# A change to a kernel

A Trainium2 kernel in Tile. Each change is traced through the code before it is run; then its result is given, and at the end why.

## The inputs

From the reference program:

~~~python
D_MODEL = 1024
BATCH = 1
SEQ = 512
DEPTH = 1
EPS = 1e-6
GLA_HEADS = 4
GLA_HDK = 48
GLA_HDV = 96
GLA_DK = GLA_HEADS * GLA_HDK
GLA_DV = GLA_HEADS * GLA_HDV
GLA_LR = 16
GLA_TAU = 16.0
GLA_CHUNK = 64
SB_HEADS = 6
SB_HD = 64
SB_W = SB_HEADS * SB_HD
SB_BLOCK = 128
POOL_WINDOWS = (2, 4, 8, 16)
POOL_GROUPS = 4
POOL_GC = 64
POOL_W = POOL_GROUPS * POOL_GC
POOL_MAX = 16
D_MIX = GLA_DV + SB_W + POOL_W
PROJ_SIZES = (GLA_DK, GLA_DK, GLA_DV, GLA_DV, GLA_LR, SB_W, SB_W, SB_W, POOL_W)
D_PROJ = GLA_DK * 2 + GLA_DV * 2 + GLA_LR + SB_W * 3 + POOL_W
MOE_GROUPS = 4
MOE_EPG = 8
N_EXPERTS = MOE_GROUPS * MOE_EPG
MOE_TOPK = 2
D_EXPERT = 256
PLE_DIM = 256
kernel_name = "hybrid_gla_stickbreak_pool_hmoe"
_drawn_inputs = setup_inputs
def setup_inputs(seed: int = 0) -> dict:
    key = jax.random.key(seed)
    ks = jax.random.split(key, 24)
    L, D = DEPTH, D_MODEL
    nrm = lambda k, shape, s: jax.random.normal(k, shape, jnp.float32) * s
    gain = lambda k, shape: 1.0 + 0.02 * jax.random.normal(k, shape, jnp.float32)
    return {
        "x": nrm(ks[0], (BATCH, SEQ, D), 1.0),
        "p": nrm(ks[1], (DEPTH, BATCH, SEQ, PLE_DIM), 1.0),
        "norm1_g": gain(ks[2], (L, D)),
        "w_in": nrm(ks[3], (L, D, D_PROJ), D ** -0.5),
        "gla_w_lr2": nrm(ks[4], (L, GLA_LR, GLA_DK), GLA_LR ** -0.5),
        "gla_b_lr": nrm(ks[5], (L, GLA_DK), 0.1),
        "gla_norm_g": gain(ks[6], (L, GLA_HDV)),
        "pool_w": nrm(ks[7], (L, POOL_GROUPS, POOL_GC, POOL_GC), POOL_GC ** -0.5),
        "pool_scale": gain(ks[8], (L, POOL_W)),
        "w_out": nrm(ks[9], (L, D_MIX, D), D_MIX ** -0.5),
        "norm2_g": gain(ks[10], (L, D)),
        "router_group_w": nrm(ks[11], (L, D, MOE_GROUPS), D ** -0.5),
        "router_group_b": nrm(ks[12], (L, MOE_GROUPS), 0.01),
        "router_exp_w": nrm(ks[13], (L, D, N_EXPERTS), D ** -0.5),
        "router_exp_b": nrm(ks[14], (L, N_EXPERTS), 0.01),
        "exp_w_gate": nrm(ks[15], (L, N_EXPERTS, D, D_EXPERT), D ** -0.5),
        "exp_w_up": nrm(ks[16], (L, N_EXPERTS, D, D_EXPERT), D ** -0.5),
        "exp_w_down": nrm(ks[17], (L, N_EXPERTS, D_EXPERT, D), D_EXPERT ** -0.5),
        "ple_norm_g": gain(ks[18], (L, D)),
        "ple_gate_w": nrm(ks[19], (L, D, D), D ** -0.5),
        "ple_gate_b": nrm(ks[20], (L, D), 0.01),
        "ple_proj_w": nrm(ks[21], (L, PLE_DIM, D), PLE_DIM ** -0.5),
        "final_norm_g": gain(ks[22], (D,)),
    }
def setup_inputs(seed=0):
    import zlib
    import numpy as np
    out = dict(_drawn_inputs(seed))
    spreads = {}
    factors = {'gla_norm_g': 14.157,
     'pool_scale': 11.63,
     'router_group_b': 8.0,
     'router_exp_b': 18.707,
     'ple_norm_g': 64.0,
     'ple_gate_b': 64.0,
     'final_norm_g': 8.01,
     'norm2_g': 4.388}
    for name, (base, spread) in spreads.items():
        noise = np.random.default_rng([zlib.crc32(name.encode()), seed]).standard_normal(out[name].shape)
        drawn = base * np.exp(spread * noise) if base else spread * noise
        out[name] = __import__('jax').numpy.asarray(drawn.astype(out[name].dtype))
    for name, factor in factors.items():
        out[name] = (out[name] * factor).astype(out[name].dtype)
    return out
~~~

## The kernel

This version passes the check below. Parts that the changes do not touch are left out, as marked.

~~~python
from contextlib import ExitStack, nullcontext
import concourse.bass as bass
import concourse.tile as tile
from concourse import mybir
from concourse._compat import with_exitstack
F32 = mybir.dt.float32
F32R = mybir.dt.float32r
BF = mybir.dt.bfloat16
I32 = mybir.dt.int32
U32 = mybir.dt.uint32
U8 = mybir.dt.uint8
AF = mybir.ActivationFunctionType
ALU = mybir.AluOpType
PSUM = bass.MemoryType.PSUM
P = 128
S = 512
D = 1024
NT = S // P
KC = D // P
EPS = 1e-6
NWP = 5
WO_EARLY = (4, 5, 6, 7)
WO_LATE = (3, 0, 1, 2)
W_IN = (384, 400, 384, 384, 256, 384, 384)
FILL = (8, 3, 0, 1, 0, 1, 0, 1, 0, 1, 1, 1, 4, 2, 2, 2, 9)
WORK = {4: (0, 3, 1), 5: (0, 3, 1), 6: (0, 3, 1), 7: (0, 3, 1), 8: (0, 1, 1),
        9: (1, 3, 1), 10: (1, 3, 1), 11: (1, 3, 1), 12: (0, 2, 1), 13: (1, 4, 1), 14: (1, 4, 1), 15: (1, 4, 1)}
AHEAD = 3
NR, NL = 4, 9
CLEAR = (7, 8, 9, 10)
CAP = 64
def bcast(ap, parts=P):
    return bass.AP(tensor=ap.tensor, offset=ap.offset, ap=[[0, parts]] + [list(a) for a in ap.ap])
class Banks:
    USES = {"pj": (0, 1, 2), "z": (3, 4, 5, 6), "po": (7,),
            "pe": (0, 1, 2), "gu": (0, 1), "dn": (2, 3), "sc": (4, 5), "s4": (4, 5, 2, 3), "pg": (0, 1, 2, 3),
            "xt": (6,), "ht": (7,), "dp": (2, 3), "z3": (4, 5, 6)}
    def __init__(self, pool):
        self.pool, self.n = pool, {}
    def __call__(self, name, use):
        i = self.n[use] = self.n.get(use, -1) + 1
        banks = self.USES[use]
        return self.pool.tile([P, 512], F32, name=name, tag=f"b{banks[i % len(banks)]}")
def rsqrt_cols(nc, pool, ms, n, tag, K):
    r = pool.tile([P, n], F32, name=tag, tag=tag, bufs=2)
    nc.gpsimd.tensor_tensor(r, ms, K["mhalf"][:, :n], ALU.pow)
    return r
def split(nc, h, l, src):
    nc.scalar.activation(h, src, AF.Copy)
    nc.vector.tensor_tensor(l, src, h.bitcast(F32), ALU.subtract)
def out_proj(nc, K, mixh, mixl, hf, t, ks):
# ... lines 52 to 54 left out
    for i, k in enumerate(ks):
        for a, b in ((mixh, 0), (mixh, 1), (mixl, 0)):
            nc.tensor.matmul(p, a[k][:, ts_], K["wo"][k][:, b, hs], start=(n == 0), stop=(n == 3 * len(ks) - 1))
            n += 1
        if i < len(ks) - 1:
            yield
    y = K["h1"][t][:, hs]
    nc.vector.tensor_tensor(y, y, p, ALU.add)
    yield
def mixers(ctx, tc, A, K, dbg):
    nc = tc.nc
    V, SC, PE, G = nc.vector, nc.scalar, nc.tensor, nc.gpsimd
    ident, mix, ps = K["ident"], K["mix"], K["ps"]
    sv = mix.tile([P, NT, 512], F32, name="sv", tag="m0")[:, :, :384]
    chunk = {}
    for i, js in ((3, (2, 3)), (1, (4, 5)), (2, (6, 7))):
        m = mix.tile([P, len(js), 2, S], F32R, name="mx", tag=f"m{i}")
# ... lines 72 to 76 left out
    pp = pctx.enter_context(tc.tile_pool(name="proj", bufs=1, side="left"))
    gectx = ExitStack()
    ge = gectx.enter_context(tc.tile_pool(name="ge", bufs=1, side="right"))
    gqT = ge.tile([P, 2, S], F32, name="gqT")
    gkT = ge.tile([P, 2, S], F32, name="gkT")
    gv = ge.tile([P, NT, 384], F32, name="gv")
    gs = ge.tile([P, NT, 384], F32, name="gs")
    sp = ge.tile([P, NT, 256], F32, name="sp")
    ntri = ge.tile([P, P], F32R, name="ntri")
    nones = ge.tile([P, P], F32R, name="nones")
    cum = ge.tile([P, P], F32R, name="cum")
    mask = ge.tile([P, 64], F32, name="mask")
    wlr2 = ge.tile([P, 256], F32, name="wlr2")
    wpool = ge.tile([P, 2, P], F32, name="wpool")
    pcol = ge.tile([P, 5], F32, name="pcol")
    pcorr = ge.tile([P, 2, 16], F32, name="pcorr")
    gng = ge.tile([P, 384], F32, name="gng")
    sbctx = ExitStack()
    sb = sbctx.enter_context(tc.tile_pool(name="sb", bufs=1, side="right"))
    half = lambda name: sb.tile([P, 16 + S], F32, name=name, tag="half", bufs=4)
    sqk = {}
    skl = K["eu"].tile([P, 3, S], F32R, name="skl", tag="u7")
    en = [0]
    def e_tile():
        n, en[0] = en[0] % 6, en[0] + 1
        return (gs, gv)[n // 3].rearrange("p t n -> p (t n)")[:, 512 * (n % 3):512 * (n % 3) + 512]
    def pj():
        return ps("pj", "pj")
    def pz():
        return ps("z", "z")
    xh = [pp.tile([P, S], F32R, name=f"xh{i}") for i in range(KC)]
    xl = [pp.tile([P, S], F32R, name=f"xl{i}") for i in range(KC)]
    g1 = pp.tile([P, KC], F32, name="g1")
    nc.scalar.dma_start(g1, A["norm1_g"])
    wp = []
    zeros = K["eu"].tile([P, 2048], F32, name="zero", tag="u6")
    G.memset(zeros[:, 256:], 0.0)
    def load_w(upto):
        with tc.high_priority() if len(wp) > 3 else nullcontext():
            while len(wp) < min(upto, 28):
                j, k0 = len(wp) // 4, 2 * (len(wp) % 4)
                raw = pp.tile([P, 2, 400], F32, name="wraw", tag="wraw", bufs=3)[:, :, :W_IN[j]]
                got = nc.sync.dma_start(raw, A["w_in"][j][:, k0:k0 + 2, :W_IN[j]])
                if len(wp) in CLEAR:
                    n = 256 * CLEAR.index(len(wp))
                    with tc.issue_after(got.ins):
                        nc.sync.dma_start(K["yd"][n:n + 256, :].rearrange("(p a) n -> p (a n)", a=2), zeros)
                w = pp.tile([P, 2, 2, 400], F32R, name="wp", tag="wp", bufs=NWP)[:, :, :, :W_IN[j]]
                split(nc, w[:, 0], w[:, 1], raw)
                wp.append(w)
    def piece(j, k):
        load_w(4 * j + k // 2 + NWP)
        w = wp[4 * j + k // 2]
        return w[:, 0, k % 2], w[:, 1, k % 2]
    xr = []
    for k in range(KC):
        tag, n = ("half", 4) if k < 7 else ("a", 2)
        xr.append(e_tile() if k < 3 else sb.tile([P, S], F32, name="xr", tag=tag, bufs=n))
# ... lines 135 to 144 left out
    with tc.issue_after(ld.ins):
        nc.sync.dma_start(ident, A["ident"])
        tri = sb.tile([P, 1280], F32, name="tri", tag="tl", bufs=2)[:, :256]
# ... lines 148 to 154 left out
    onec = pp.tile([P, 1], F32, name="onec")
    V.memset(onec, 1.0)
    ms = pp.tile([P, NT], F32, name="ms")
    rs = pp.tile([P, NT], F32, name="rs")
    R = pp.tile([P, S], F32, name="R")
    def warm(n):
        V.memset(zeros[:, :256], 0.0)
        z = zeros.bitcast(BF)[:, :512]
        p = pj()
        for _ in range(n):
            PE.matmul(p, z[:, :P], z, start=True, stop=True)
    def rms_cols():
        pm = ps("pm", "po")
        for t in range(NT):
            PE.matmul(pm[:, t:t + 1], xr[0][:, t * P:(t + 1) * P], onec, start=True, stop=True)
        V.tensor_scalar(ms, pm[:, :NT], 1.0 / D, EPS, ALU.mult, ALU.add)
        G.tensor_tensor(rs, ms, K["mhalf"][:, :NT], ALU.pow)
    def rms_row():
        pr = ps("pr", "po")
        for t in range(NT):
            PE.transpose(pr[:, t * P:(t + 1) * P], rs[:, t:t + 1].to_broadcast([P, P]), ident)
        SC.activation(R, pr, AF.Copy)
    def proj_T(j, blocks, at={}):
# ... lines 178 to 186 left out
        def rest():
            for (_, out, scale), q in zip(blocks, p):
                if isinstance(out, list):
                    for i, o in enumerate(out):
                        V.tensor_tensor(o, q[64 * i:64 * i + 64], R[64 * i:64 * i + 64], ALU.mult)
                elif scale is None:
                    V.tensor_tensor(out, q, R, ALU.mult)
                else:
                    V.scalar_tensor_tensor(out, q, scale, R, ALU.mult, ALU.mult)
        return rest
    def proj_tok(j, out, at={}, lr=None):
# ... lines 198 to 211 left out
    def sb_head(h, out):
# ... lines 213 to 215 left out
        th = sb.tile([P, 1280], F32R, name="th", tag="th", bufs=2)
        tl = sb.tile([P, 1280], F32R, name="tl", tag="tl", bufs=2)
        a = out[i0] = sb.tile([P, 1280], F32, name="a", tag="a", bufs=2)
        below = None
        def parts(o, n, t):
            V.tensor_copy(th[:, o:o + n], t[:, :n])
            V.tensor_tensor(tl[:, o:o + n], t[:, :n], th[:, o:o + n].bitcast(F32), ALU.subtract)
# ... lines 223 to 277 left out
    def pool_mix(c, u):
        w = [sb.tile([P, 1280], F32, name="pw", tag=("a", "tl")[c], bufs=2)[:, :16 + S] for _ in range(2)]
        cur = u
        steps = (1, 2) if c == 0 else (1, 2, 4, 8)
        for i, d in enumerate(steps):
            nxt = w[i % 2]
            lo = 64 if i == len(steps) - 1 else 0
            if lo:
                V.tensor_copy(nxt[:64, :], cur[:64, :])
# ... lines 287 to 296 left out
    def log_sigmoid(out, x, tmp):
        SC.activation(tmp, x, AF.Abs)
        SC.activation(tmp, tmp, AF.Exp, scale=-1.0)
        SC.activation(tmp, tmp, AF.Ln, bias=1.0)
        V.scalar_tensor_tensor(out, x, 0.0, tmp, ALU.min, ALU.subtract)
    def gate_decay():
        for t in range(NT):
            p = pz()[:, :256]
            r = slice(32 * t, 32 * t + 32)
            PE.matmul(p, lrT[r], wlr2[r], start=True, stop=True)
            log_sigmoid(sp[:, t], p, e_tile()[:, :256])
    def gate_silu(t):
        tmp, sig = (gl.tile([P, 384], F32, name=n, tag=n, bufs=2) for n in ("tmp", "sig"))
        log_sigmoid(sig, gs[:, t, :], tmp)
        SC.activation(sig, sig, AF.Exp)
        G.tensor_tensor(gs[:, t, :], gs[:, t, :], gng, ALU.mult)
        G.tensor_tensor(gs[:, t, :], gs[:, t, :], sig, ALU.mult)
    def qk(j, *which, at={}):
        src = [half("sq")[:, :S] for _ in which]
        out = proj_T(j, [(i, x, 0.125 if kind == "q" else None) for x, (i, kind, c) in zip(src, which)], at)
        def rest():
            out()
            for x, (i, kind, c) in zip(src, which):
                if c not in sqk:
                    sqk[c] = K["eu"].tile([P, 4, S], F32R, name="sqk", tag=f"u{4 + c}")
# ... lines 322 to 332 left out
        return rest
    with tc.manual_schedule(engines={mybir.EngineType.PE}):
        warm(9)
        rest = qk(0, (0, "q", 0), (1, "k", 0), (2, "q", 1), at={7: rms_cols})
# ... lines 337 to 366 left out
    for k in WO_EARLY:
        w = K["wo"][k] = K["eu"].tile([P, 2, D], F32R, name="wo", tag=f"u{k}")
        for hf in range(2):
            raw = pp.tile([P, 2, 400], F32, name="wraw", tag="wraw", bufs=3).rearrange("p k n -> p (k n)")[:, :512]
# ... lines 371 to 375 left out
    hp = ctx.enter_context(tc.tile_pool(name="hp", bufs=1, side="left"))
    K["hp"] = hp
    hh = [hp.tile([P, 2, D], F32, name=f"h1_{j}", tag=f"h{j}") for j in range(2)]
# ... lines 379 to 382 left out
    def fill(n):
        for _ in range(n):
            next(parts, None)
    gctx = ExitStack()
    gl = gctx.enter_context(tc.tile_pool(name="gl", bufs=1, side="right"))
    E1 = gl.tile([P, 2, S], F32, name="E1")
    spl, sph = (gl.tile([P, NT, 256], F32R, name="sp2", tag=tag) for tag in ("E2", "E3"))
    kot = sp
    spf = sp.rearrange("p t n -> p (t n)")
    att = [gl.tile([P, NT, 64], F32, name=f"att{h}") for h in range(4)]
    ST = mix.tile([P, 2, 7, 96], F32, name="ST", tag="m0")
    o = gv
    oms = gl.tile([P, NT, 4], F32, name="oms")
# ... lines 396 to 398 left out
    for t in range(NT):
        SC.activation(sph[:, t], sp[:, t], AF.Copy)
        V.tensor_tensor(spl[:, t], sp[:, t], sph[:, t].bitcast(F32), ALU.subtract)
    chunks = lambda a: a.rearrange("p (n s) -> p n s", s=64)
    hv = lambda a: a.rearrange("p (h v) -> p h v", h=4)
    pe = ExitStack()
    pe.enter_context(tc.manual_schedule(engines={mybir.EngineType.PE}))
    cums = []
    for c in range(2):
# ... lines 408 to 412 left out
    E2, E3 = (gl.tile([P, 2, S], F32, name=tag, tag=tag) for tag in ("E2", "E3"))
# ... lines 414 to 457 left out
    def heads(t):
# ... lines 459 to 477 left out
        V.tensor_tensor(o[:, t], gs[:, t], o[:, t], ALU.mult)
    def finish(t):
        p = ps("pt", "z")
        for c in range(3):
            PE.transpose(p[:, c * P:(c + 1) * P], o[:, t, c * P:(c + 1) * P], ident)
        pv = p[:, :384].rearrange("p (c n) -> p c n", c=3)
        ts_ = slice(t * P, (t + 1) * P)
        SC.activation(m[:, :, 0, ts_], pv[:, :2], AF.Copy)
        SC.activation(mixh[2][:, ts_], pv[:, 2], AF.Copy)
        V.tensor_tensor(m[:, :, 1, ts_], pv[:, :2], m[:, :, 0, ts_].bitcast(F32), ALU.subtract)
        V.tensor_tensor(mixl[2][:, ts_], pv[:, 2], mixh[2][:, ts_].bitcast(F32), ALU.subtract)
# ... lines 489 to 491 left out
    m = mix.tile([P, 2, 2, S], F32R, name="mx", tag="m0")
    for j in range(2):
        mixh[j], mixl[j] = m[:, j, 0], m[:, j, 1]
    for t in range(NT):
        finish(t)
        fill(FILL[13 + t])
    pe.close()
# ... lines 499 to 505 left out
def body(tc, A, out, dbg=None, stage=9):
    nc = tc.nc
    G = nc.gpsimd
    with ExitStack() as ctx:
        K = {}
        per = ctx.enter_context(tc.tile_pool(name="per", bufs=1, side="left"))
        K["mix"] = ctx.enter_context(tc.tile_pool(name="mix", bufs=1, side="right"))
        K["ident"] = per.tile([P, P], F32, name="ident")
        K["mhalf"] = per.tile([P, 16], F32, name="mhalf")
        G.memset(K["mhalf"], -0.5)
        K["eu"] = ctx.enter_context(tc.tile_pool(name="eu", bufs=1, side="left"))
        K["ps"] = Banks(ctx.enter_context(tc.tile_pool(name="ps", bufs=1, space=PSUM)))
        nc.scalar.preload_act_table_set("natural_log_exp_and_others")
        K["dram"] = ctx.enter_context(tc.tile_pool(name="dram", bufs=1, space=bass.MemoryType.DRAM))
        K["yd"] = K["dram"].tile([2 * S, D], F32, name="yd")
# ... lines 521 to 523 left out
def ffn(ctx, tc, A, K, mixh, mixl, out, dbg, stage):
    nc = tc.nc
    V, SC, PE, G = nc.vector, nc.scalar, nc.tensor, nc.gpsimd
    AX = mybir.AxisListType.X
    ident, mix = K["ident"], K["mix"]
    dram, yd = K["dram"], K["yd"]
    ul = ctx.enter_context(tc.tile_pool(name="ul", bufs=1, side="left"))
    cw = ctx.enter_context(tc.tile_pool(name="cw", bufs=1, side="left"))
    mw = ctx.enter_context(tc.tile_pool(name="mw", bufs=1, side="left"))
    ur = ctx.enter_context(tc.tile_pool(name="ur", bufs=1, side="right"))
    h1 = K["h1"]
    ring = [(ul, f"u{i}") for i in range(3, NL)] + [(K["eu"], f"u{k}") for k in WO_EARLY]
    ring += [(ul, "u2")] + [(ur, f"u{i}") for i in range(NR)]
    raw_slots = ring[NL - 4], (ul, "u2")
    wo_slots = [(ul, "u0"), (ul, "u1"), (mix, "m1"), (mix, "m2")]
    ring += wo_slots[:2]
    slot_of = {}
    def unit(dt, shape, slot=None):
        slot = slot or ring.pop(0)
        u = slot[0].tile(shape, dt, name="unit", tag=slot[1])
        slot_of[id(u)] = slot, u
        return u
    def free(*us):
        ring.extend(slot_of[id(u)][0] for u in us)
    def big(n, dt=F32, shape=(P, D)):
        return mw.tile(list(shape), dt, name="big", tag=f"big{n}")
    def xt_half(hf, dt=F32):
        return mw.tile([P, 4, P], dt, name="xT", tag=f"xT{hf}")
    order = ExitStack()
    order.enter_context(tc.manual_schedule(engines={mybir.EngineType.SP}))
    g2c = cw.tile([P, KC], F32, name="g2c")
    rw = cw.tile([P, KC, 36], F32, name="rw", tag="rw")
    rb = mw.tile([P, 36], F32, name="rb")
    cm = cw.tile([P, 3, P], BF, name="cm")
    io = cw.tile([P, 104], F32, name="io")
    g3c = cw.tile([P, KC], F32, name="g3c")
    stri, ones, identb = cm[:, 0], cm[:, 1], cm[:, 2]
    iota32, iota64 = io[:, 0:32], io[:, 32:96]
    cmf = cw.tile([P, 576], F32, name="cmf", tag="cmf")[:, :384]
    ps = K["ps"]
    wo = K["wo"]
    def load_wo():
        raws = [unit(F32, [P, 2, D], slot) for slot in raw_slots]
        for i, k in enumerate(WO_LATE):
            raw = raws[i // 2][:, i % 2]
            nc.sync.dma_start(raw, A["w_out"][k])
            wo[k] = unit(F32R, [P, 2, D], wo_slots[i])
            SC.activation(wo[k][:, 0], raw, AF.Copy)
            (V if i >= 2 else G).tensor_tensor(wo[k][:, 1], raw, wo[k][:, 0].bitcast(F32), ALU.subtract)
    def part(hf, t, ks):
        for _ in out_proj(nc, K, mixh, mixl, hf, t, ks):
            pass
    slab, loads = {}, []
    def load_units(m=96):
        while ring and m and len(slab) < 96:
            n, m = len(slab), m - 1
            n = n - n % 6 + (0, 3, 1, 4, 2, 5)[n % 6]
            slab[n] = unit(F32, [P, 2048])
            loads.append(nc.sync.dma_start(slab[n], A["w_exp"][n // 3, n % 3]).ins)
            if len(loads) > AHEAD:
                tc.add_manual_dep(loads[-1], loads[-1 - AHEAD].name,
                                  mybir.DependencyInfo(mybir.DependencyClass.Sync, mybir.DependencyReason.DATA))
    load_wo()
    load_units(6)
# ... lines 588 to 597 left out
    hd = dram.tile([S, D], F32, name="hd")
    Ab = mw.tile([P, NT, 40], BF, name="Ab")
    pre = mw.tile([P, NT, 4], F32, name="pre")
    pr_ = cw.tile([P, 576], F32, name="pr", tag="cmf")
# ... lines 602 to 604 left out
    gp = mw.tile([P, NT, 8], F32, name="gp")
    V.memset(gp, -3.0e38)
    def small(name, n, dt=F32, bufs=2):
        return mw.tile([P, n], dt, name=name, tag=name, bufs=bufs)
    def zt(name):
        return ps(name, "z")
    rt_in, rt_r = {}, {}
    def route_in(t, hf):
# ... lines 613 to 621 left out
        junk = mw.tile([P, 512], BF, name="junk", tag="hidT")
# ... lines 623 to 625 left out
    def logits(t, hf):
        ms2, hT, pl = rt_in[t]
        for k in range(4 * hf, 4 * hf + 4):
            PE.matmul(pl[:, :36], hT[hf][:, k % 4], rw[:, k], start=(k == 0), stop=(k == KC - 1))
# ... lines 630 to 669 left out
    def position(t):
        pp = ps("pp", "z3" if t > 1 else "z")
        for j in range(t):
            PE.matmul(pp[:, :36], ones, Ab[:, j, :36], start=(j == 0), stop=False)
        PE.matmul(pp[:, :36], stri, Ab[:, t, :36], start=(t == 0), stop=True)
        V.scalar_tensor_tensor(posA[:, t], Ab[:, t, :32], -1024.0, pp[:, :32], ALU.mult, ALU.add)
        SC.activation(pre[:, t], pp[:, 32:36], AF.Copy)
    def rms_parts(t):
        d = small("rp", 1)
        a = rt_r[t]
        for c in range(10, 13):
            V.tensor_copy(Rt[:, t, :, c:c + 1], a[:, None, :].to_broadcast([P, 16, 1]))
            if c < 12:
                V.tensor_tensor(d, a, Rt[:, t, 0, c:c + 1], ALU.subtract)
                a = d
    def weights(t, g8, e8, id2, c0):
# ... lines 686 to 700 left out
        V.scalar_tensor_tensor(cw, c0, wk[:, 0:1], c1, ALU.mult, ALU.add)
        rt = lambda i: Rt[:, t, :, 2 * i:2 * i + 2]
        pe = lambda a: a.rearrange("p (i e) -> p i e", e=2)
        V.tensor_copy(rt(0), pe(cw))
        V.tensor_tensor(pe(c0), pe(cw), rt(0), ALU.subtract)
# ... lines 706 to 708 left out
    halves = [(t, hf) for t in range(NT) for hf in range(2)]
    def run(steps, n=99):
        for _ in range(n):
            if next(steps, 0) == 0:
                return False
        return True
    with tc.manual_schedule(engines={mybir.EngineType.PE}):
        for hf in range(2):
            part(hf, 0, WO_LATE[:2])
        for n in range(len(halves) - 1):
            part(halves[n][1], halves[n][0], WO_LATE[2:] if n < 2 else WO_LATE)
            if n >= 2:
# ... lines 721 to 723 left out
            if n >= 2:
                t, hf = halves[n - 2]
                if hf:
                    run(route(t))
                    rms_parts(t)
                    load_units(2)
                    if t > 0:
                        position(t - 1)
                        run(weights(t - 1, *chosen[t - 1]))
                elif t > 1:
                    position(t - 1)
                    run(weights(t - 1, *chosen[t - 1]))
        with tc.manual_schedule(engines={mybir.EngineType.DVE}):
            last_part = out_proj(nc, K, mixh, mixl, 1, NT - 1, WO_LATE)
            run(last_part, 2)
            logits(NT - 2, 1)
            steps = [route(t) for t in (NT - 2, NT - 1)]
            run(steps[0], 7)
            run(last_part)
        ring.extend(((mix, "m3"), (mix, "m1"), (mix, "m2")))
        for hf in range(2):
            route_in(NT - 1, hf)
# ... lines 746 to 753 left out
    SL = mw.tile([P, 4, 14], F32, name="SL")
    wsl = mw.tile([P, 16], F32, name="wsl")
    rsl = mw.tile([P, 16], F32, name="rslot")
    idx = mw.tile([P, 16], I32, name="idx")
    idy = mw.tile([P, 16], I32, name="idy")
    xg2 = mix.tile([P, 2, D], F32, name="xg", tag="m0")
# ... lines 760 to 762 left out
    def slot_sums(i, c0, c1):
        p = ps("sl", "ht")
        for t in range(NT):
            PE.matmul(p[:, c0:c1], Dm[i][:, t].rearrange("p e s -> p (e s)"), Rt[:, t, i, c0:c1], start=(t == 0), stop=(t == NT - 1))
        V.tensor_copy(SL[:, i % 4, c0:c1], p[:, c0:c1])
    def one_hot(i, t):
        if t == 0:
            Dm[i] = mw.tile([P, NT, 2, 64], BF, name="Dm", tag="Dm")
        V.tensor_tensor(Dm[i][:, t], iota64[:, None, :].to_broadcast([P, 2, 64]),
                        posA[:, t, 2 * i:2 * i + 2, None].to_broadcast([P, 2, 64]), ALU.is_equal)
    def fetch(i):
        slot_sums(i, 6 if i < 2 else 0, 8 if i < 2 else 14 if i == 15 else 13)
        V.scalar_tensor_tensor(idx[:, i:i + 1], SL[:, i % 4, 6:7], 1024.0, SL[:, i % 4, 7:8], ALU.add, ALU.add)
        G.indirect_dma_start(out=xg[i % 2], out_offset=None, in_=hd,
                             in_offset=bass.IndirectOffsetOnAxis(ap=idx[:, i:i + 1], axis=0),
                             bounds_check=S - 1, oob_is_err=False)
    def slots_of(i):
        for t in range(NT):
            one_hot(i, t)
        fetch(i)
    def slot_weights(i):
        if i < 2:
            slot_sums(i, 0, 13)
        no = small("no", 1)
        V.tensor_tensor(no, SL[:, i % 4, 6:7], SL[:, i % 4, 7:8], ALU.add)
        for e in range(2):
            r = slice(64 * e, 64 * e + 64)
            V.tensor_reduce(wsl[r, i:i + 1], SL[r, i % 4, :6].rearrange("p (c e) -> p e c", e=2)[:, e], AX, ALU.add)
            V.scalar_tensor_tensor(idy[r, i:i + 1], SL[r, i % 4, 8 + e:9 + e], 1024.0, no[r], ALU.add, ALU.add)
        r, w = rsl[:, i:i + 1], wsl[:, i:i + 1]
        V.tensor_reduce(r, SL[:, i % 4, 10:13], AX, ALU.add)
        V.scalar_tensor_tensor(w, r, r, w, ALU.mult, ALU.mult)
    def one_hot_0(t):
        V.tensor_tensor(hot[:, t].rearrange("p (e s) -> p e s", e=2), iota64[:, None, :].to_broadcast([P, 2, 64]),
                        posA[:, t, 0:2, None].to_broadcast([P, 2, 64]), ALU.is_equal)
    x0 = []
    def spread(t):
        if t == 0:
            x0.extend(ps("x0", "dp") for _ in range(2))
        for c in range(KC):
            PE.matmul(x0[c // 4][:, c % 4 * P:(c % 4 + 1) * P], h1[t][:, c * P:(c + 1) * P], hot[:, t],
                      start=(t == 0 and c % 4 == 0), stop=(t == NT - 1), skip_group_check=True)
    def gather_T(i, hf):
        xTs[i, hf] = xt_half(hf)
        if i == 0:
            p = x0[hf]
        else:
            p = ps("xt", "dn" if hf else "xt")
            for k in range(4):
                PE.transpose(p[:, k * P:(k + 1) * P], xg[i % 2][:, (4 * hf + k) * P:(4 * hf + k + 1) * P], ident)
        V.tensor_tensor(xTs[i, hf], p.rearrange("p (a b) -> p a b", a=4),
                        g2c[:, 4 * hf:4 * hf + 4, None].to_broadcast([P, 4, P]), ALU.mult)
    hid_, out_, DTs = {}, {}, {}
    def gate_up(i, between):
        w = [[slab[6 * i + 3 * e + j] for j in range(3)] for e in range(2)]
        gu = ps("gu", "gu")
        for k in range(KC):
# ... lines 820 to 824 left out
        sg, hid = mw.tile([P, 256], F32, name="sg", tag="hidT"), cw.tile([P, 256], F32, name="hid", tag="rw")
# ... lines 826 to 831 left out
    def down(i, behind=lambda n: None):
        w, hid = hid_[i]
        pT = ps("ht", "ht")[:, :256].rearrange("p (f n) -> p f n", f=2)
        hT = mw.tile([P, 2, P], F32, name="hidT", tag="hidT")
# ... lines 836 to 842 left out
        for hf in range(2):
# ... lines 844 to 858 left out
        if i < 15:
            G.indirect_dma_start(out=yd, out_offset=bass.IndirectOffsetOnAxis(ap=idy[:, i:i + 1], axis=0), in_=o, in_offset=None,
                                 bounds_check=2 * S - 1, oob_is_err=False)
    order.enter_context(tc.manual_schedule(engines={mybir.EngineType.PE}))
    load_units(1)
    with tc.manual_schedule(engines={mybir.EngineType.DVE}):
        run(steps[0])
        for t in (0, 1):
            one_hot_0(t)
        logits(NT - 1, 1)
        run(steps[1], 3)
        position(NT - 2)
        spread(0)
        run(steps[1], 2)
        one_hot_0(NT - 2)
        spread(1)
        run(steps[1])
        for t in (NT - 2, NT - 1):
            rms_parts(t)
# ... lines 878 to 883 left out
        for hf in range(2):
            gather_T(0, hf)
        one_hot(1, NT - 1)
    ring.extend(((K["hp"], "h0"), (K["hp"], "h1")))
    load_units()
    def first():
        with tc.manual_schedule(engines={mybir.EngineType.DVE}):
            fetch(1)
            steps = [weights(t, *chosen[t]) for t in (NT - 2, NT - 1)]
            for w in steps:
                run(w, 1)
            for w in steps:
                run(w)
        with tc.issue_after(K["exp"].ins):
            SC.preload_act_table_set("sigmoid_and_others")
    perm_d = dram.tile([S, 1], I32, name="perm")
    perm, perm2 = (mw.tile([P, NT], I32, name=n) for n in ("perm1", "perm2"))
    off = mw.tile([P, 4], F32, name="off")
    def ranks():
        po = ps("of", "sc")
# ... lines 904 to 918 left out
    def rows_of(dst, src, ix, n):
        G.indirect_dma_start(out=dst, out_offset=None, in_=src, in_offset=bass.IndirectOffsetOnAxis(ap=ix, axis=0),
                             bounds_check=n - 1, oob_is_err=False)
    pl, eo = {}, []
    def ple_load():
        pl["p"], pl["w"] = unit(F32, [P, 2, D]), unit(F32, [P, 2, D])
        nc.sync.dma_start(pl["w"], A["ple_proj_w"])
        for t in range(NT):
            rows_of(pl["p"][:, 0, t * 256:t * 256 + 256], A["p"], perm[:, t:t + 1], S)
    def ple_steps(pT, n):
        for j in range(8):
            t, hf = j // 2, j % 2
            p = ps("pe", "sc")
            for c in range(0, 512, n):
                for k in range(2):
                    m = hf * 512 + c
                    PE.matmul(p[:, c:c + n], pT(t, k), pl["w"][:, k, m:m + n], start=(k == 0), stop=(k == 1))
                    if c + n == 512 and k:
                        SC.activation(eo[t // 2][:, t % 2, hf * 512:hf * 512 + 512], p, AF.Copy)
                    yield
    def ple_work():
        a, b = pl["p"][:, 0], pl["p"][:, 1]
        for j in range(2):
            p = ps("xt", "xt")
            for c in range(4):
                PE.transpose(p[:, c * P:(c + 1) * P], a[:, (4 * j + c) * P:(4 * j + c + 1) * P], ident)
            SC.activation(b[:, 512 * j:512 * j + 512], p, AF.Copy)
            yield
        yield from ple_steps(lambda t, k: b[:, (2 * t + k) * P:(2 * t + k + 1) * P], 512)
    gr, rows_ = [], []
    hs_, ys, T = {}, {}, {}
    def gate_load(j):
        gr.append(unit(F32, [P, 2, D]))
        nc.sync.dma_start(gr[j], A["ple_gate_w"][:, 2 * j:2 * j + 2])
    def rows_load():
        rows_.append(unit(F32, [P, 2, D]))
        nc.sync.dma_start(rows_[0][:, 0], bcast(A["ple_gate_b"]))
        nc.sync.dma_start(rows_[0][:, 1], bcast(A["final_norm_g"]))
        K["h3"] = unit(F32, [P, 4, 512])
    def load_h(j):
        u = unit(F32, [P, 2, D])
        for n in range(2):
            hs_[2 * j + n] = u[:, n]
            rows_of(u[:, n], hd, perm[:, 2 * j + n:2 * j + n + 1], S)
    def load_y(t):
        if t not in ys:
            ys[t] = unit(F32, [P, 2, D])
        for r, ix in enumerate((perm, perm2)):
            rows_of(ys[t][:, r], yd, ix[:, t:t + 1], 2 * S)
    def begin(t):
        T[t] = dict(h=hs_[t], x=unit(F32, [P, 2, D], slot_of[id(ys[t])][0]), e=eo[t // 2][:, t % 2], n=t)
    def add_y(t, rs=(0, 1)):
        for r in rs:
            V.tensor_tensor(hs_[t], hs_[t], ys[t][:, r], ALU.add)
    def mean_sq(ms, m):
        if ms is None:
            ms = small("msq", 1)
            V.tensor_scalar(ms, m, 1.0 / D, EPS, ALU.mult, ALU.add)
        else:
            V.scalar_tensor_tensor(ms, m, 1.0 / D, ms, ALU.mult, ALU.add)
        return ms
    def turn(q, hf):
        p = ps("xt", "xt")
        for k in range(4):
            PE.transpose(p[:, k * P:(k + 1) * P], q["h"][:, (4 * hf + k) * P:(4 * hf + k + 1) * P], ident)
        V.tensor_tensor(q["x"][:, 0, hf * 512:hf * 512 + 512].rearrange("p (a b) -> p a b", a=4),
                        p.rearrange("p (a b) -> p a b", a=4),
                        g3c[:, 4 * hf:4 * hf + 4, None].to_broadcast([P, 4, P]), ALU.mult)
    def rms(q):
        m2 = small("pm", 2)
        for hf in range(2):
            hs = slice(hf * 512, hf * 512 + 512)
            SC.activation(q["x"][:, 1, hs], q["h"][:, hs], AF.Square, accum_out=m2[:, hf:hf + 1])
        ms = mean_sq(mean_sq(None, m2[:, 0:1]), m2[:, 1:2])
        q["r"] = rsqrt_cols(nc, mw, ms, 1, "rsp", K)
    def prep(q):
        for hf in range(2):
            turn(q, hf)
        rms(q)
    def finish(q, store, pieces, bank):
        m, ms, ot = small("lm", 4), None, q["x"][:, 1]
        for j, (c0, n) in enumerate(pieces):
            hs = slice(c0, c0 + n)
            p = ps("pg", bank)[:, :n]
            for k in range(KC):
                PE.matmul(p, q["x"][:, 0, k * P:k * P + P], gr[k // 2][:, k % 2, hs], start=(k == 0), stop=(k == KC - 1))
                if k < KC - 1:
                    yield
            g = K["h3"][:, 2 * (q["n"] % 2) + c0 // 512, c0 % 512:c0 % 512 + n]
            V.scalar_tensor_tensor(g, p, q["r"], rows_[0][:, 0, hs], ALU.mult, ALU.add)
            SC.activation(g, g, AF.Sigmoid)
            V.tensor_tensor(g, g, q["e"][:, hs], ALU.mult)
            V.tensor_tensor(g, g, q["h"][:, hs], ALU.add)
            SC.activation(ot[:, hs], g, AF.Square, accum_out=m[:, j:j + 1])
            V.tensor_tensor(ot[:, hs], g, rows_[0][:, 1, hs], ALU.mult)
            ms = mean_sq(ms, m[:, j:j + 1])
            if j < len(pieces) - 1:
                yield
        r = rsqrt_cols(nc, mw, ms, 1, "rsl", K)
        SC.activation(ot[:, :384], ot[:, :384], AF.Copy, scale=r)
        V.tensor_scalar(ot[:, 384:], ot[:, 384:], r, None, ALU.mult)
        store(q, ot)
        yield
    def by_group(q, ot):
        G.indirect_dma_start(out=out, out_offset=bass.IndirectOffsetOnAxis(ap=perm[:, q["n"]:q["n"] + 1], axis=0), in_=ot, in_offset=None,
                             bounds_check=S - 1, oob_is_err=False)
    def tile_work(t):
        add_y(t)
        begin(t)
        for hf in range(2):
            turn(T[t], hf)
            yield
        rms(T[t])
        yield from finish(T[t], by_group, ((0, 512), (512, 512)), "sc")
    def all_work():
        yield from ple_work()
        free(pl["p"], pl["w"])
        for t in range(2):
            yield from tile_work(t)
    work = all_work()
    DT = {}
    def last_slots():
        ra = small("ra", 4)
        V.tensor_scalar(ra, iota32[:, :4], -64.0, SL[:, 15 % 4, 13:14], ALU.mult, ALU.add)
        V.tensor_scalar(ra, ra, -1025.0, None, ALU.add)
        d = xt_half(0, F32R)
        V.tensor_tensor(d.rearrange("p a (b s) -> p (a b) s", b=2)[:, :4], iota64[:, None, :].to_broadcast([P, 4, 64]),
                        ra[:, :, None].to_broadcast([P, 4, 64]), ALU.is_equal)
        DT.update({2: d[:, 0], 3: d[:, 1]})
    def scatter(t, hf):
        sc = ps("sc", "sc")
        for q in range(2):
            PE.matmul(sc, DT[t], out_[15][hf][q], start=(q == 0), stop=(q == 1))
        y = hs_[t][:, 512 * hf:512 * hf + 512]
        V.tensor_tensor(y, y, sc, ALU.add)
    ov = {}
    def beyond():
        cws = mw.tile([P, NT, 32], F32, name="cws", tag="Dm")
        cwe = cws.rearrange("p t (i e) -> p t i e", e=2)
        V.tensor_tensor(cwe, Rt[:, :, :, 0:2], Rt[:, :, :, 2:4], ALU.add)
        V.tensor_tensor(cwe, cwe, Rt[:, :, :, 4:6], ALU.add)
        V.scalar_tensor_tensor(cws, posA, CAP - 1024.0, cws, ALU.is_ge, ALU.mult)
        om, omx = mw.tile([P, 1], BF, name="om"), small("omx", 4)
        V.tensor_reduce(omx[:, 0:1], cws, mybir.AxisListType.XY, ALU.max)
        V.tensor_scalar(omx[:, 1:2], off[:, 2:3], float(P), None, ALU.is_lt)
        V.tensor_scalar(omx[:, 2:3], off[:, 3:4], 2.0 * P, None, ALU.is_lt)
        V.tensor_reduce(omx[:, 3:4], omx[:, :3], AX, ALU.max)
        V.tensor_scalar(om, omx[:, 3:4], 0.0, None, ALU.is_gt)
        ov.update(cws=cws, om=om)
    def count_beyond():
        on = ov["on"] = mw.tile([1, 1], I32, name="on")
        po = ps("pov", "xt")
        PE.matmul(po[:1, :1], ov["om"], ones[:, :1], start=True, stop=True)
        V.tensor_copy(on, po[:1, :1])
    def between(i):
        n = WORK.get(i, (0, 0, 0))[1]
        def go(k):
            if i == 0 and k == 0:
                first()
            if i == 1 and k == 6:
                ranks()
            if k == (0 if i else KC - 1) and i + 2 < 16:
                slots_of(i + 2)
            if k == 4 and i < 2:
                for t in range(NT):
                    one_hot(i, t)
            if k == (2 if i > 1 else 6):
                slot_weights(i)
            if k in (1, 3, 5, 6)[:n]:
                run(work, 1)
            if i in (8, 12) and k == 6:
                load_y(i // 4 - 2)
            if i == 15 and k == 2:
                beyond()
            if i == 15 and k == 5:
                last_slots()
        return go
    ends = ExitStack()
    for i in range(16):
        if i == 14:
            ends.enter_context(tc.manual_schedule(engines={mybir.EngineType.Activation, mybir.EngineType.DVE}))
        ahead, _, behind = WORK.get(i, (0, 0, 0))
        run(work, ahead)
        gate_up(i, between(i))
        free(*(slab[6 * i + n] for n in (0, 3, 1, 4)))
        if i == 15:
            break
        if i == 2:
            ple_load()
        if i == 3:
            eo += [unit(F32, [P, 2, D]) for _ in range(2)]
        if i == 5:
            for j in range(4):
                gate_load(j)
        if i == 7:
            rows_load()
            load_h(0)
        if i in (7, 11):
            ys[i // 4 - 1] = unit(F32, [P, 2, D])
        if i == 13:
            load_h(1)
        load_units()
        gather_T(i + 1, 1)
        run(work, behind)
        down(i, lambda n: gather_T(i + 1, 0))
        free(slab[6 * i + 2], slab[6 * i + 5])
        if i == 14:
            for t in (2, 3):
                load_y(t)
        load_units()
    run(work, WORK[15][2])
    def behind_down(n):
        if n < 2:
            add_y(2, (n,))
            run(work, 1)
    down(15, behind_down)
    for t in (2, 3):
        if t == 3:
            add_y(3)
        begin(t)
        for hf in range(2):
            scatter(t, hf)
        if t == 2:
            prep(T[2])
            count_beyond()
    run(work)
    steps = finish(T[2], by_group, ((0, 512), (512, 512)), "pg")
    run(steps, 10)
    prep(T[3])
    run(steps)
    run(finish(T[3], by_group, ((0, 512), (512, 256), (768, 256)), "pg"))
    free(slab[92], slab[95], *(T[t]["x"] for t in range(NT)))
    ends.close()
    order.close()
    n_over = nc.values_load(ov["on"][0:1, 0:1], min_val=0, max_val=P)
    def overflow(h, slots):
        ocd = dram.tile([32, P, NT], F32, name="ocd")
        for t in range(NT):
            nc.sync.dma_start(ocd.rearrange("e p t -> p e t")[:, :, t], ov["cws"][:, t])
        with tc.For_i(0, 32, 1) as e:
            w = [unit(F32, [P, 2048], slots[j]) for j in range(3)]
            for j in range(3):
                nc.sync.dma_start(w[j], A["w_exp"][bass.ds(e, 1), j].rearrange("o p n -> (o p) n"))
            oc = mw.tile([P, NT], F32, name="oc")
            nc.sync.dma_start(oc, ocd[bass.ds(e, 1)].rearrange("o p n -> (o p) n"))
            for t in range(NT):
                xr = unit(F32, [P, 2, D], slots[7])[:, 0]
                nc.sync.dma_start(xr, hd[t * P:(t + 1) * P, :])
                xT = [xt_half(hf) for hf in range(2)]
                for hf in range(2):
                    p = ps("xt", "xt")
                    for k in range(4):
                        PE.transpose(p[:, k * P:(k + 1) * P], xr[:, (4 * hf + k) * P:(4 * hf + k + 1) * P], ident)
                    V.tensor_tensor(xT[hf], p.rearrange("p (a b) -> p a b", a=4),
                                    g2c[:, 4 * hf:4 * hf + 4, None].to_broadcast([P, 4, P]), ALU.mult)
                gu = ps("gu", "gu")
                for k in range(KC):
                    PE.matmul(gu, xT[k // 4][:, k % 4], w[k // 4][:, 512 * (k % 4):512 * (k % 4) + 512], start=(k == 0), stop=(k == KC - 1))
                sg, hid = mw.tile([P, 256], F32, name="sg", tag="hidT"), cw.tile([P, 256], F32, name="hid", tag="rw")
                SC.activation(sg, gu[:, :256], AF.Sigmoid, scale=rt_r[t])
                SC.activation(hid, gu[:, :256], AF.Copy, scale=oc[:, t:t + 1])
                V.tensor_tensor(hid, hid, gu[:, 256:], ALU.mult)
                V.tensor_tensor(hid, hid, sg, ALU.mult)
                V.tensor_scalar(hid, hid, rt_r[t], rt_r[t], ALU.mult, ALU.mult)
                pT = ps("ht", "ht")[:, :256].rearrange("p (f n) -> p f n", f=2)
                hT = mw.tile([P, 2, P], F32, name="hidT", tag="hidT")
                for f in range(2):
                    PE.transpose(pT[:, f], hid[:, f * P:(f + 1) * P], ident)
                SC.activation(hT, pT, AF.Copy)
                for hf in range(2):
                    dn = ps("dn", "dn")
                    for f in range(2):
                        PE.matmul(dn, hT[:, f], w[2][:, 1024 * f + 512 * hf:1024 * f + 512 * hf + 512],
                                  start=(f == 0), stop=(f == 1))
                    y = h[t][:, 512 * hf:512 * hf + 512]
                    V.tensor_tensor(y, y, dn, ALU.add)
    def other_path():
        slots = ring[:9]
        assert len(slots) == 9
        hu = [unit(F32, [P, 2, D], slots[3 + j]) for j in range(2)]
        h = [hu[t // 2][:, t % 2] for t in range(NT)]
        o = unit(F32, [P, 2, D], slots[5])
        for hf in range(2):
            oh, ol = out_[15][hf]
            V.tensor_tensor(o[:, 0, 512 * hf:512 * hf + 512], oh.bitcast(F32), ol.bitcast(F32), ALU.add)
        G.indirect_dma_start(out=yd, out_offset=bass.IndirectOffsetOnAxis(ap=idy[:, 15:16], axis=0), in_=o[:, 0], in_offset=None,
                             bounds_check=2 * S - 1, oob_is_err=False)
        for t in range(NT):
            nc.sync.dma_start(h[t], hd[t * P:(t + 1) * P, :])
            y = unit(F32, [P, 2, D], slots[6])
            nc.sync.dma_start(y, yd.rearrange("(r n) d -> n r d", r=2)[t * P:(t + 1) * P])
            for r in range(2):
                V.tensor_tensor(h[t], h[t], y[:, r], ALU.add)
        overflow(h, slots)
        pT = unit(F32, [P, 2, D], slots[5])
        nc.sync.dma_start(pT[:, 0], A["pT"])
        pl["w"] = unit(F32, [P, 2, D], slots[6])
        nc.sync.dma_start(pl["w"], A["ple_proj_w"])
        run(ple_steps(lambda t, k: pT[:, 0, k * S + t * P:k * S + (t + 1) * P], 512))
        for t in range(NT):
            q = dict(h=h[t], x=unit(F32, [P, 2, D], slots[8]), e=eo[t // 2][:, t % 2], n=t)
            prep(q)
            run(finish(q, lambda q, ot: nc.sync.dma_start(out[q["n"] * P:(q["n"] + 1) * P, :], ot), ((0, 512), (512, 512)), "pg"))
    with tc.If(n_over > 0):
        other_path()
def pack(inp):
    import numpy as np
    f = np.float32
    g = {k: np.asarray(v) for k, v in inp.items()}
    d = {}
    x = g["x"].reshape(S, D)
    d["x"] = x
    d["xT"] = np.ascontiguousarray(x.T.reshape(KC, P, S))
    cols = lambda v: np.ascontiguousarray(v.reshape(-1, P).T)
    d["norm1_g"] = cols(g["norm1_g"])
    w = g["w_in"][0]
    sizes = (192, 192, 384, 384, 16, 384, 384, 384, 256)
    parts, off = [], 0
    for s in sizes:
        parts.append(w[:, off:off + s])
        off += s
    gq, gk, gvw, gow, glr, sq, sk, svw, pu = parts
    def pad48(a):
        return np.pad(a.reshape(-1, 4, 48), ((0, 0), (0, 0), (0, 16))).reshape(-1, 256)
    blk = lambda a, i: a[:, i * P:(i + 1) * P]
    head = lambda a, h: a[:, 48 * h:48 * h + 48]
    piece = lambda a, i: a[:, 144 + 16 * i:160 + 16 * i]
    gla = [head(gq, 0), piece(gq, 0), head(gq, 1), piece(gq, 1), head(gk, 0), piece(gk, 0), head(gk, 1), piece(gk, 1),
           head(gq, 2), piece(gq, 2), head(gk, 2), piece(gk, 2)]
    chunks = [[blk(sq, 0), blk(sk, 0), blk(sq, 1)], [svw, glr], [blk(sk, 1), blk(sq, 2), blk(sk, 2)], gla, [pu], [gvw], [gow]]
    d["w_in"] = np.zeros((7, P, KC, 400), f)
    for j, c in enumerate(chunks):
        d["w_in"][j, :, :, :W_IN[j]] = np.concatenate(c, 1).reshape(KC, P, W_IN[j]).transpose(1, 0, 2)
    wl = np.zeros((4, 32, 256), f)
    wl[:, :16] = pad48(g["gla_w_lr2"][0])
    wl[:, 16] = pad48(g["gla_b_lr"].reshape(1, 192))[0]
    d["w_lr2"] = wl.reshape(P, 256)
    wp = np.zeros((P, 2, P), f)
    for i in range(4):
        r = slice(64 * (i % 2), 64 * (i % 2) + 64)
        wp[r, i // 2, r] = g["pool_w"][0, i]
    d["pool_w"] = wp
    win = np.array([2, 4, 8, 16], f)
    wcol = np.repeat(win, 64).reshape(2, P)
    gain = np.where(np.arange(P) % 64 < 48, 48 ** -0.5, 0.0)
    d["pool_cols"] = np.concatenate([(1.0 / wcol).T, cols(g["pool_scale"]), gain[:, None]], 1).astype(f)
    tt = np.arange(1, 17, dtype=f)
    d["pool_corr"] = np.ascontiguousarray((wcol[:, :, None] / np.minimum(tt, wcol[:, :, None])).transpose(1, 0, 2)).astype(f)
    d["gla_g"] = np.tile(g["gla_norm_g"].reshape(-1), 4)
    i = np.arange(P)
    same = (i[:, None] // 64) == (i[None, :] // 64)
    below, chunk = i[:, None] <= i[None, :], same / 16.0
    d["triangles"] = np.concatenate([-(i[:, None] >= i[None, :]).astype(f), (chunk * below).astype(f)], 1)
    d["mask"] = (i[:, None] % 64 <= i[None, :64]).astype(f)
    d["w_out"] = g["w_out"][0].reshape(KC, P, D)
    d["norm2_c"] = cols(g["norm2_g"])
    rw = np.concatenate([g["router_group_w"][0], g["router_exp_w"][0]], 1)
    d["router_w"] = np.ascontiguousarray(rw.reshape(KC, P, 36).transpose(1, 0, 2))
    d["router_b"] = np.concatenate([g["router_group_b"][0], g["router_exp_b"][0]])
    cm = np.ones((P, 3, P), f)
    cm[:, 0] = i[:, None] < i[None, :]
    cm[:, 2] = np.eye(P)
    d["count_m"] = cm.reshape(P, 384)
    io = np.zeros((P, 104), f)
    io[:, :32] = np.arange(32)
    io[:, 32:96] = np.where(np.arange(64) < CAP, np.arange(64) - 1024, 9999)
    for t in range(NT):
        io[:, 96 + 2 * t] = i
        io[:, 97 + 2 * t] = 128 * t - 1024
    d["iotas"] = io
    d["p"] = g["p"][0, 0]
    d["pT"] = np.ascontiguousarray(g["p"][0, 0].T.reshape(2, P, S).transpose(1, 0, 2)).reshape(P, 2 * S)
    d["ple_proj_w"] = np.ascontiguousarray(g["ple_proj_w"][0].reshape(2, P, D).transpose(1, 0, 2))
    d["ple_gate_w"] = np.ascontiguousarray(g["ple_gate_w"][0].reshape(KC, P, D).transpose(1, 0, 2))
    d["ple_gate_b"] = g["ple_gate_b"][0]
    d["ple_norm_c"] = cols(g["ple_norm_g"])
    d["final_norm_g"] = g["final_norm_g"]
    ex = np.empty((32, 3, P, 4, 512), f)
    for n, o in (("exp_w_gate", 0), ("exp_w_up", 256)):
        ex[:, :2, :, :, o:o + 256] = g[n][0].reshape(32, 2, 4, P, 256).transpose(0, 1, 3, 2, 4)
    ex[:, 2] = g["exp_w_down"][0].reshape(32, 2, P, D).transpose(0, 2, 1, 3).reshape(32, P, 4, 512)
    d["w_exp"] = ex.reshape(32, 3, P, 2048)
    d["ident"] = np.eye(P, dtype=f)
    return d
_NAMES = ("x", "p", "norm1_g", "w_in", "gla_w_lr2", "gla_b_lr", "gla_norm_g", "pool_w", "pool_scale", "w_out",
          "norm2_g", "router_group_w", "router_group_b", "router_exp_w", "router_exp_b", "exp_w_gate", "exp_w_up",
          "exp_w_down", "ple_norm_g", "ple_gate_w", "ple_gate_b", "ple_proj_w", "final_norm_g")
def kernel(**inputs):
    import numpy as np
    import concourse.bacc as bacc
    from concourse.bass_utils import run_bass_kernel_spmd
    nc = bacc.Bacc("TRN2", target_bir_lowering=False, num_devices=1)
    packed = pack({n: inputs[n] for n in _NAMES})
    arrays, A = {}, {}
    for n, a in packed.items():
        a = np.ascontiguousarray(a)
        arrays[f"in_{n}_dram"] = a
        A[n] = nc.dram_tensor(f"in_{n}_dram", a.shape, mybir.dt.from_np(a.dtype), kind="ExternalInput").ap()
    out = nc.dram_tensor("out_0_dram", (S, D), F32, kind="ExternalOutput").ap()
    with tile.TileContext(nc, schedule_with_timeline_sim=True) as tc:
        body(tc, A, out)
    r = run_bass_kernel_spmd(nc, [arrays], core_ids=[0])
    return r.results[0]["out_0_dram"].reshape(1, S, D)
~~~

## The check

Each version is built for the chip and then run in the instruction-level simulator with its race detector on. The run must end, and the outputs must be finite and agree with the reference within bounds. A version can fail by a data race, a semaphore race, a deadlock, NaN or inf, wrong values, a read of memory that it has not written, or a refusal by the build. The simulator fills memory that was never written with NaN and refuses most reads of bytes that still belong to an earlier tile. Tile gives a tile its slot at its first write; tiles of one tag take their slots in the order in which the code first writes them, while other ready work may be reordered; a deadlock over slots is found when the kernel is built. The race detector takes semaphore waits and drains, with what follows from them, as order. Queue order serves between TensorE's matmuls and transposes, except in the row-tile case below; on another engine it does not order a compute instruction's write after an earlier compute instruction's read, whatever the distance. It also counts as data races, when nothing orders them, two engines on one PSUM bank and 32-partition quadrant, reads included; two matmuls from different row tiles of one tiling mode into one bank and quadrant; and two Pool instructions in which different Q7 cores both read or both write the same 16 partitions, the cores being counted from each operand's start partition. A wait on an engine's compute instruction covers its earlier compute instructions. Most reads of SBUF or PSUM bytes last written under another tensor's name are refused, padding included.

## Change 1, to the kernel above

~~~diff
--- before.py
+++ after.py
@@ -1147,7 +1147,7 @@
     prep(T[3])
     run(steps)
     run(finish(T[3], by_group, ((0, 512), (512, 256), (768, 256)), "pg"))
-    free(slab[92], slab[95], *(T[t]["x"] for t in range(NT)))
+    free(slab[92], slab[95])
     ends.close()
     order.close()
     n_over = nc.values_load(ov["on"][0:1, 0:1], min_val=0, max_val=P)
@@ -1193,8 +1193,8 @@
                     y = h[t][:, 512 * hf:512 * hf + 512]
                     V.tensor_tensor(y, y, dn, ALU.add)
     def other_path():
-        slots = ring[:9]
-        assert len(slots) == 9
+        slots = ring[:8]
+        assert len(slots) == 8, len(slots)
         hu = [unit(F32, [P, 2, D], slots[3 + j]) for j in range(2)]
         h = [hu[t // 2][:, t % 2] for t in range(NT)]
         o = unit(F32, [P, 2, D], slots[5])
@@ -1215,10 +1215,14 @@
         pl["w"] = unit(F32, [P, 2, D], slots[6])
         nc.sync.dma_start(pl["w"], A["ple_proj_w"])
         run(ple_steps(lambda t, k: pT[:, 0, k * S + t * P:k * S + (t + 1) * P], 512))
-        for t in range(NT):
-            q = dict(h=h[t], x=unit(F32, [P, 2, D], slots[8]), e=eo[t // 2][:, t % 2], n=t)
-            prep(q)
-            run(finish(q, lambda q, ot: nc.sync.dma_start(out[q["n"] * P:(q["n"] + 1) * P, :], ot), ((0, 512), (512, 512)), "pg"))
+        with tc.manual_schedule(engines={mybir.EngineType.DVE}):
+            qs = [dict(h=h[t], x=unit(F32, [P, 2, D], slot_of[id(T[t]["x"])][0]), e=eo[t // 2][:, t % 2], n=t) for t in range(NT)]
+            for q in qs:
+                for hf in range(2):
+                    turn(q, hf)
+            for q in qs:
+                rms(q)
+                run(finish(q, lambda q, ot: nc.sync.dma_start(out[q["n"] * P:(q["n"] + 1) * P, :], ot), ((0, 512), (512, 512)), "pg"))
     with tc.If(n_over > 0):
         other_path()
 def pack(inp):
~~~

### Trace

**Step 1. The hunks.**
- Hunk 1: `free` drops the four `T[t]["x"]` slots. It touches the list `ring` only.
- Hunk 2: `slots = ring[:8]`, and the assert now wants 8. It touches `slots[0..7]` as used by `other_path` and `overflow`.
- Hunk 3: four `x` tiles on the tags of `T[t]["x"]` replace four tiles on `slots[8]`. All `turn` calls come first, then `rms` and `finish` per tile, under a DVE `manual_schedule`. It touches banks "xt" (b6) and "pg" (b0..b3), tags `pm`, `msq`, `rsp`, `lm`, `rsl`, and `K["h3"]`.

**Step 2. Size of `ring`: additions.** Does `ring` hold 8 entries when `other_path` is traced?
- Initial: `range(3, NL)` gives 6, `WO_EARLY` 4, `(ul,"u2")` 1, `ur` 4, `wo_slots[:2]` 2. Total 17.
- `ring.extend(m3, m1, m2)` makes 20, and `h0, h1` make 22.
- `load_wo` passes explicit slots and pops nothing.
- So 22 slots circulate. The final size is 22 minus the slots popped and never returned.

**Step 3. Size of `ring`: removals.**
- Slabs: 96 are popped. Indices 6i+{0,3,1,4} are freed for i = 0..15, 6i+{2,5} for i = 0..14, and 92 and 95 at the end. Net 0.
- `ple_load` pops 2, and `free(pl["p"], pl["w"])` returns them when `work` passes `ple_work`. Net 0.
- `eo`: 2 held. `gate_load` four times: 4 held. `rows_load`: 2 held (`rows_[0]`, `K["h3"]`). `load_h(0)` and `load_h(1)`: 2 held.
- `ys`: i=7 gives `ys[0]`, i=11 gives `ys[1]`, and `load_y(2)` and `load_y(3)` at i=14 pop two more. 4 in all. `load_y(0)` at i=8 and `load_y(1)` at i=12 find their entries and pop nothing.
- `begin` uses `slot_of[id(ys[t])][0]` and pops nothing.
- Held after the change: 2+4+2+2+4 = 14. So 22 − 14 = 8 from the printed lines. With the old `free` it was 12.

**Step 4. Do the omitted lines pop more?** `out_[15]` is read in `other_path` and must outlive the main path. It is set inside `down`, whose deciding lines are left out, as are lines 588–597, 602–604 and 760–762. The old assert proves only 4 + n ≥ 9, that is n ≥ 5. The printed count gives n = 8, which meets the new assert with no slack. The helper `big`, with tags `big{n}` in `mw`, is called in no printed line, and its tiles take nothing from `ring`. On the printed lines `len(slots) == 8` holds.

**Step 5. Which slots are these 8?** With exactly 8 entries, `ring[:8]` is the whole list: the slots not held by `eo`, `gr`, `rows_`, `h3`, `hs_` or `ys`. The last two are those of `slab[92]` and `slab[95]`.
- Uses: `slots[0..2]` for `w[j]`, `slots[3]` and `slots[4]` for `hu`, `slots[5]` for `o` then `pT`, `slots[6]` for `y` then `pl["w"]`, `slots[7]` for `xr`. The highest index left is 7, since the only `slots[8]` line is removed.
- Before the change the ring was: six earlier frees, then 92, 95, x0..x3. Entries 0..7 are therefore identical in both versions, because the `x` slots were appended after 92 and 95. Only entry 8, the slot of `T[0]["x"]`, differed.
- `slab[92]` and `slab[95]` are last read in `down(15)`, before the `If`, so both can be released.

**Step 6. The four new `x` tiles.** `slot_of[id(T[t]["x"])]` was set by `unit` in `begin`. `slot_of` stores `u` itself, so the ids stay valid. The four slots came from four separate pops with no free in between, so they are four distinct tags with one buffer each, and none is among the 8.
- Shape `[P, 2, D]` F32 is 8192 bytes, the size these tags already have. There is no growth.
- Is the previous owner read later? `T[t]["x"]` is last read by `store(q, ot)` in the main `finish`. `other_path` reads `out_[15]`, `idy`, `ov["cws"]`, `eo`, `gr`, `rows_` and `h3`, never `T[t]`. Each new tile waits only on a release outside the block and earlier than it.

**Step 7. Slot cycles in the new order.**
- Turns: q0 hf0, q0 hf1, … q3 hf1 make eight tiles on b6. Each takes four transposes, then one `V.tensor_tensor` read into `q["x"][:, 0, ...]`. Tile n+1 waits on that DVE read, which needs only its own `x` slot. With one shared slot, q1's turn would wait on q0's store, which lies behind it in DVE order. The four tags from step 6 remove that edge.
- `rms(q0)`: `pm` buffer 0. `msq` is written by `mean_sq(None, ...)`, updated in place and read by Pool's `pow`. `rsp` buffer 0 is read in `finish` through `q["r"]`.
- `finish(q0)`: `lm`, then a second `msq` (the other buffer), then `rsl`.
- q1's `msq` reuses the buffer freed by q0's first `pow`. q2's `rsp` reuses q0's, whose last reader is q0's second `scalar_tensor_tensor`, earlier in DVE order. q3 reuses q1's likewise.
- Had `rms` moved up as well, four live `rsp` tiles would meet `bufs=2`. It stays inside `for q in qs:` directly before `finish`, so at most two are live.
- "pg" takes two tiles per q over four banks. Each is read once by DVE before its bank comes round again.

**Step 8. Reads before writes.**
- `q["x"][:, 0]`: both halves of 512 columns are written by `turn` before the matmuls read `k*P:k*P+P`, k = 0..7.
- `q["x"][:, 1]`: written by the `Square` activations in `rms`, rewritten by ScalarE and then VectorE in `finish`, all 1024 columns, before `ot[:, :384]` and `ot[:, 384:]` are scaled and stored.
- `turn` reads `h[t]`, complete after `overflow`. `finish` only reads `q["h"]`, so hoisting the turns leaves their input the same.
- `h3` index `2*(n%2) + c0//512` runs 0,1 / 2,3 / 0,1 / 2,3. It is one tile, and Tile tracks its reuse.

**Step 9. Races and legality.** The instructions and operands are the same as in `prep` and `finish`. Each DVE instruction has at most one PSUM input, and all SBUF inputs start at partition 0. `turn` writes `x[:, 0]` on DVE while `rms` writes `x[:, 1]` on ScalarE, which are disjoint SBUF bytes. On b6, PE and DVE are ordered by tile release. ScalarE touches PSUM only in the preceding `ple_steps`, on b4 and b5. The four stores write disjoint rows of `out`. The order forced on DVE is program order, which contains no backward dependency. On a `manual_schedule` inside an `If`, the Trainium skill does not say. The scope opens and closes within the block, after `ends.close()` and `order.close()`.

**Step 10. Weighing.** No printed line yields a certain fault. The tightest point is the assert: 8 counted against 8 wanted, with `down` partly left out. A pop in omitted lines would mean a refusal at build. Second is the new schedule scope inside the `If`. The riskiest new access is q1's `turn` writing its `x` before q0's `finish`. It is closed by `x=unit(F32, [P, 2, D], slot_of[id(T[t]["x"])][0])`, which gives each t its own tag, already released and kept out of `ring` by hunk 1. The forecast is a pass.

Verdict before the run: it passes the check (chance of passing: 80 in 100).

### Result

The version passed the check. It also gave the right result on a Trainium2 chip.

## Why change 1 passed

A near version deadlocked:

~~~text
DeadlockException: Deadlock detected!
Tile rsp_4839 (needed by I-4840, InstTensorTensor from kernel.py::46) is waiting for a slot of tag 'rsp' (without tag= or offset=, a tile's tag is its name) of pool 'mw' (bufs=2); all of that tag's slots are held by rsp_4799, rsp_4819.
Tile msq_4877 (needed by I-4878, InstTensorScalarPtr from kernel.py::976) is waiting for a slot of tag 'msq' (without tag= or offset=, a tile's tag is its name) of pool 'mw' (bufs=2); all of that tag's slots are held by msq_4836, msq_4856.
Tile pg_4957 (needed by I-4958, InstMatmult from kernel.py::1004) is waiting for a slot of tag 'b2' of pool 'ps' (bufs=1); all of that tag's slots are held by pg_4879.
[cut]
~~~

From that version to this one:

~~~diff
--- before.py
+++ after.py
@@ -1219,6 +1219,8 @@
             qs = [dict(h=h[t], x=unit(F32, [P, 2, D], slot_of[id(T[t]["x"])][0]), e=eo[t // 2][:, t % 2], n=t) for t in range(NT)]
             for q in qs:
-                prep(q)
+                for hf in range(2):
+                    turn(q, hf)
             for q in qs:
+                rms(q)
                 run(finish(q, lambda q, ot: nc.sync.dma_start(out[q["n"] * P:(q["n"] + 1) * P, :], ot), ((0, 512), (512, 512)), "pg"))
     with tc.If(n_over > 0):
~~~

The risk is hoisting work for all four tiles ahead of the first `finish` while DVE is held to program order. Only `turn` is hoisted. It writes `q["x"][:, 0]`, and `slot_of[id(T[t]["x"])][0]` gives each t its own tag, which the shorter `free` keeps out of `ring`.

The line that keeps it right is `rms(q)` inside the second `for q in qs:`. `rsqrt_cols` allocates `rsp` with `bufs=2`, and `q["r"]` is last read by `V.scalar_tensor_tensor(g, p, q["r"], ...)` in `finish`. So q2's `rsp` takes a slot whose readers are earlier in DVE order.

The near version called `prep(q)` four times first, and `prep` includes `rms`. The message shows `rsp_4839` waiting on `rsp_4799` and `rsp_4819`, likely q2 on q0 and q1. Its `pow` cannot run, so its input, likely `msq_4836`, stays held, and so does `msq_4856` (likely q3). `msq_4877`, from q0's first `mean_sq` in `finish` (q3's second `mean_sq` updates its tile in place and allocates none), then gets no slot. It precedes q0's last read of `q["r"]` in DVE order, which closes the cycle.

The rule comes from the code and the message: a tag holds `bufs` live tiles, and a slot returns only after its tile's last use, read or write. The main path also calls `prep`, but `prep(T[3])` follows only `prep(T[2])` once `run(work)` has finished tiles 0 and 1, so two are live. The build found the deadlock, so that version gave no program.

The trace in hindsight. Step 7 decided it: "four live `rsp` tiles would meet `bufs=2`" is the near version's deadlock, and it named `rms` staying before `finish` as the guard. Step 9 is false in saying that ScalarE touches PSUM only in `ple_steps`: `overflow` also has it read `gu` (b0, b1) and `pT` (b7), though earlier and ordered by tile release, so the conclusion stands. Step 6's "no free in between" holds only for the four `ys` slots themselves, since slabs are freed between those pops; the tags are still distinct. The ring count holds on the printed lines: 6+4+1+4+2 = 17, plus 3 and 2 gives 22, less 14 held gives 8. Step 4 rested on left-out lines of `down`; the build passing the assert settles that at least 8 slots remained. Step 9's doubt about `manual_schedule` inside the `If` is settled for the build. No run shows whether `n_over > 0` held, so the values of `other_path` count as not run. Step 10 ranked the assert and the `x` tags above the `rsp` slots.

To carry over. When a change hoists a per-tile step ahead of its consumers under a forced engine order, count for each tag the step allocates how many tiles are live at once against `bufs`, and find each tile's last reader in that order.
